# A change to a kernel

A Trainium2 kernel in raw Bass. Each change is traced through the code before it is run; then its result is given, and at the end why.

## The inputs

From the reference program:

~~~python
D_MODEL = 1024
BATCH = 1
SEQ = 1024
DEPTH = 1
CHUNK = 64
Q_BLOCK = 128
EPS = 1e-6
N_BRANCHES = 4
BRANCH_WIDTH = D_MODEL // 4
HEADS = 4
HEAD_DIM = BRANCH_WIDTH // HEADS
D_FF = 4 * D_MODEL
DN_DK = HEAD_DIM
DN_DV = HEAD_DIM
CONV_K = 4
MLA_NOPE = HEAD_DIM
MLA_ROPE = HEAD_DIM // 2
MLA_V = HEAD_DIM
MLA_Q_LORA = D_MODEL // 4
MLA_KV_LORA = D_MODEL // 8
ROPE_THETA = 10000.0
GLA_DK = HEAD_DIM // 2
GLA_DV = HEAD_DIM
GLA_RANK = 16
GLA_TAU = 16.0
FOX_DH = HEAD_DIM
IN_SIZES = (
    HEADS * (2 * DN_DK + DN_DV), HEADS * DN_DV, HEADS, HEADS,
    MLA_Q_LORA, MLA_KV_LORA, MLA_ROPE,
    HEADS * GLA_DK, HEADS * GLA_DK, HEADS * GLA_DV, HEADS * GLA_DV, GLA_RANK,
    HEADS * FOX_DH, HEADS * FOX_DH, HEADS * FOX_DH, HEADS,
)
IN_WIDTH = sum(IN_SIZES)
CTX_LEN = 256
GRID_W = 64
N_MIXERS = 4
BRANCH_W = D_MODEL // 2
MIX_W = N_MIXERS * BRANCH_W
HEAD_DIM_2 = 64
N_HEADS_A = BRANCH_W // HEAD_DIM_2
A_CONV = 4
RG_C = 8.0
B_CONV = 3
C_CONV = 31
N_IN_SLOTS = 11
def setup_inputs(seed=0):
    out = dict(first_inputs(seed))
    for name, value in second_inputs(seed + 1).items():
        if name != "x":
            out[name + "_2"] = value
    return out
def setup_inputs(seed=0):
    import zlib
    import numpy as np
    out = dict(_drawn_inputs(seed))
    spreads = {}
    factors = {'mla_q_norm': 5.526,
     'mla_kv_norm': 3.896,
     'ctx_2': 46.04,
     'mod_b_2': 3.359,
     'norm_g_2': 4.476,
     'a_br_2': 59.477,
     'a_bi_2': 42.465,
     'c_ln_g_2': 174.918,
     'c_ln_b_2': 200.0,
     'c_pw_b_2': 200.0,
     'd_b_2': 37.552,
     'd_scale_2': 8.0,
     'gla_gate_bias': 5.248,
     'c_ctx_2': 8.0}
    for name, (base, spread) in spreads.items():
        noise = np.random.default_rng([zlib.crc32(name.encode()), seed]).standard_normal(out[name].shape)
        drawn = base * np.exp(spread * noise) if base else spread * noise
        out[name] = jnp.asarray(drawn.astype(out[name].dtype))
    for name, factor in factors.items():
        out[name] = (out[name] * factor).astype(out[name].dtype)
    return out
~~~

## The kernel

This version passes the check below. Parts that the changes do not touch are left out, as marked.

~~~python
from contextlib import ExitStack
import numpy as np
import concourse.bass as bass
from concourse import mybir
F32 = mybir.dt.float32
F32R = mybir.dt.float32r
ALU = mybir.AluOpType
ACT = mybir.ActivationFunctionType
AX_X = mybir.AxisListType.X
P = 128
S = 1024
D = 1024
KT = D // P
HALF = 512
NH = S // HALF
BLK = S // P
HEADS, DH = 4, 64
CH = 64
GDK = 32
ROPE = 32
# ... lines 21 to 23 left out
GRID_W = 64
WINDOWS = (2, 4, 8, 16)
WK = 8
class Steps:
    def __init__(self, c, engine, spec):
        self.c, self.engine, self.sem, self.base = c, engine, c.steps[engine], c.base[engine]
        self.at, self.count, self.order, n = {}, {}, [], 0
        for item in spec:
            what, k = item if isinstance(item, tuple) else (item, 1)
            turns = (what,) if isinstance(what, str) else what
            for m, name in enumerate(turns):
                assert name not in self.at, name
                self.at[name], self.count[name] = (n + m + 1, len(turns)), k
            self.order += list(turns) * k
            n += k * len(turns)
        self.n, self.next = n, 0
    def place(self, name, k=None):
        k = self.count[name] - 1 if k is None else k
        assert 0 <= k < self.count[name], (name, k)
        return self.at[name][0] + k * self.at[name][1]
    def value(self, name, k=None, i=0):
        return i * self.n + (self.base + self.place(name, k))
    def value_before(self, name, i, k=None):
        assert self.base >= self.n
        return i * self.n + (self.base - self.n + self.place(name, k))
    def step(self, name):
        assert self.order[self.next] == name, (self.engine, self.order[self.next], name)
        self.next = (self.next + 1) % self.n
        return self.sem
    def end(self, iterations=1):
        assert self.next == 0, (self.engine, self.order[self.next])
        self.c.base[self.engine] = self.base + iterations * self.n
class Core:
    def __init__(self, nc, ctx):
        self.nc, self.ctx, self.used = nc, ctx, {}
# ... lines 59 to 71 left out
        self.psum = ctx.enter_context(nc.psum_tensor("psum", [P, 8, HALF], F32))
# ... lines 73 to 80 left out
    def sb(self, name, shape, dtype=F32, ctx=None, side="left"):
        self.used[name] = self.used.get(name, 0) + 1
        if self.used[name] > 1:
            name = f"{name}_{self.used[name]}"
        return (ctx or self.ctx).enter_context(self.nc.sbuf_tensor(name, shape, dtype,
                                                                    side=side))
# ... lines 87 to 261 left out
class EarlyGates:
# ... lines 263 to 272 left out
    def begin(self, n, hidden, bank, then=None):
# ... lines 274 to 277 left out
        self.n, self.hidden, self.bank, self.following = n, hidden, bank, then
# ... lines 279 to 307 left out
    def pe_program(self, pe):
        c, nc = self.c, self.nc
        for u in range(self.n):
            s = u % 2
            for h in range(NH):
                half = 2 * u + h
                bank = self.bank(half)
                for k in range(KT):
# ... lines 316 to 321 left out
                    at = slice(k * P, (k + 1) * P)
# ... lines 323 to 402 left out
        for name, (program, at) in self.programs.items():
# ... lines 404 to 425 left out
def bcast(ap, n):
    return ap.unsqueeze(2).broadcast_to([ap.shape[0], ap.shape[1], n])
def over_heads(ap, n=HEADS):
    return ap.unsqueeze(1).broadcast_to([ap.shape[0], n, ap.shape[1]])
def heads(ap, n=HEADS):
    return ap.rearrange("p (h m) -> p h m", h=n)
# ... lines 432 to 441 left out
    c.ident = c.sb("identity", [P, P])
# ... lines 443 to 445 left out
    dma, vecs = Steps(c, "dma", [("load", 48)]), Steps(c, "vec", [("eps", 2)])
# ... lines 447 to 461 left out
def norm_input(nc, c, t, hidden):
    with ExitStack() as ctx:
# ... lines 464 to 471 left out
        vecs = Steps(c, "vec", ["rstd", ("scaled", half), "rstd_1", ("scaled_1", half),
                                ("low", KT * NH)])
        pes = Steps(c, "pe", [("turned", KT * NH)])
# ... lines 475 to 479 left out
        with nc.Block() as block:
# ... lines 481 to 488 left out
            def _(a):
                for h in range(NH):
                    for b in range(half):
# ... lines 492 to 497 left out
                        at = half * h + b
# ... lines 499 to 515 left out
            def _(v):
# ... lines 517 to 525 left out
                for g in range(KT * NH):
                    h, k = g // KT, g % KT
                    v.wait_ge(act.sem, act.value("high", g))
                    cols = slice(h * HALF, (h + 1) * HALF)
# ... lines 530 to 558 left out
class Modulation:
# ... lines 560 to 562 left out
        self.row = c.sb("mod_row", [P, D], ctx=ctx)
        self.sums = c.sb("mod_sums", [P, 3 * KT, 2], ctx=ctx)
# ... lines 565 to 570 left out
        self.column, self.rows = self.COLUMNS[turn]
        self.act = Steps(c, "act", ["silu"] + [f"summed{n}" for n in self.rows])
        finish = ["mod", "scale", "times", "plus", "gate"] if turn == 2 else []
        self.vecs = Steps(c, "vec", [f"product{n}" for n in self.rows] + finish)
        self.act.end()
        self.vecs.end()
        self.before = list(self.turns)
# ... lines 578 to 587 left out
    def at(self, q):
# ... lines 589 to 610 left out
        c, nc, vecs, mod = self.c, self.nc, self.vecs, self.sums
# ... lines 612 to 624 left out
def tokens_to_channels(nc, c, o_tok, out_dram, early, portions, gate=None, gain=None, norm=False,
                       out=None, meanwhile=None):
    with ExitStack() as ctx:
# ... lines 628 to 634 left out
        vecs = Steps(c, "vec", (["sums", "rstd", "scaled"] if norm else []) + [("out", 4)])
        pes = Steps(c, "pe", [("turned", 4)])
# ... lines 637 to 639 left out
        with nc.Block() as block:
# ... lines 641 to 644 left out
                    a.wait_ge(vecs.sem, vecs.value("sums"))
# ... lines 646 to 651 left out
            def _(v):
# ... lines 653 to 663 left out
                for g in range(4):
                    t, h = g // 2, g % 2
                    cols = slice(h * HALF, (h + 1) * HALF)
# ... lines 667 to 671 left out
                    else:
                        nc.vector.tensor_copy(o[:, t, cols], c.psum[:, g, :]).then_inc(
# ... lines 674 to 700 left out
def channels_to_tokens(nc, c, src, dst):
    pes = Steps(c, "pe", [("turned", 4)])
    vecs = Steps(c, "vec", [("kept", 4)])
    with nc.Block() as block:
        @block.tensor
        def _(p):
            for g in range(4):
                for q in range(2):
                    for t in range(2):
                        mm = nc.tensor.transpose(
                            c.psum[:, g, (2 * q + t) * P:(2 * q + t + 1) * P],
                            src[:, t, (2 * g + q) * P:(2 * g + q + 1) * P], c.ident[:])
# ... lines 713 to 718 left out
                    dst[:, 2 * g:2 * g + 2, :].rearrange("p b n -> p (b n)"), c.psum[:, g, :]).then_inc(
                    vecs.step("kept"), 1)
# ... lines 721 to 727 stand in the diff
        o_tok = c.sb("dn_out_tokens", [P, BLK + 1, 256], ctx=ctx)
        with ExitStack() as inner:
# ... lines 730 to 736 stand in the diff
                        lambda half: 7 if 8 <= half < 25 else 6 + half % 2, (t["w_in"], 10, KT))
            delta_net_inputs(nc, c, t, proj, rows, g_tok, small, padded_rows, masks, select, early)
            delta_net_chunks(nc, c, t, proj, padded_rows, g_tok, o_tok, masks, select, early)
# ... lines 740 to 742 left out
def delta_net_inputs(nc, c, t, proj, rows, g_tok, small, padded_rows, masks, select, early):
    with ExitStack() as ctx:
# ... lines 745 to 754 left out
        vecs = Steps(c, "vec", ["zero", ("conv", 24), "rstd", "relu", "soft", "g", "gc", "to_end",
                                ("unit", 4), ("g_tok", 2)])
        pes = Steps(c, "pe", ["sums", ("spread", 4), ("turned", 2)])
# ... lines 758 to 764 left out
        with nc.Block() as block:
# ... lines 766 to 775 left out
            def _(a):
# ... lines 777 to 790 left out
                a.wait_ge(pes.sem, pes.value("sums"))
# ... lines 792 to 795 left out
                nc.scalar.activation(rows[0:4, :], small[0:4, 0, :], ACT.Sigmoid).then_inc(
# ... lines 797 to 810 left out
                nc.scalar.copy(rows[96:100, :], soft[gl, :]).then_inc(act.step("kept"), 1)
                nc.scalar.activation(rows[gl, :], soft[gl, :], ACT.Exp).then_inc(
                    act.step("decay"), 1)
                nc.scalar.activation(rows[64:68, :], small[gl, 0, :], ACT.Exp).then_inc(
# ... lines 815 to 817 left out
            def _(v):
# ... lines 819 to 853 left out
                nc.vector.tensor_tensor(
                    small[gl, 0, :].rearrange("p (n m) -> p n m", m=CH),
                    by_chunk[:, :, CH - 1:CH].broadcast_to([4, S // CH, CH]), by_chunk,
                    ALU.subtract).then_inc(vecs.step("to_end"), 1)
# ... lines 858 to 863 left out
                for g in range(2):
                    v.wait_ge(pes.sem, pes.value("turned", g))
                    nc.vector.tensor_copy(
                        g_tok[:, 4 * g:4 * g + 4, :],
                        heads(c.psum[:, 4 + g, :])[:, :, 96:100]).then_inc(vecs.step("g_tok"), 1)
# ... lines 869 to 901 left out
def place(h):
    return 2 * (h % 2) + h // 2
def by_parity(tile):
    return tile[:].rearrange("p (a m) n -> p a (m n)", a=2)
def delta_net_chunks(nc, c, t, proj, rows, g_tok, o_tok, masks, select, early):
    with ExitStack() as ctx:
        def sb(name, *shape):
            return c.sb("dn_" + name, [P, *shape], ctx=ctx)
        ks, qs, kb, kbe, kt, vb = (sb(n, 2, P) for n in
# ... lines 911 to 921 stand in the diff
        state, fading = sb("state", 2, P), sb("state_decayed", 2, P)
        levels = range(1, LEVELS)
        carried = {"pe": {1: "read0", 2: "add0", 3: "read1", 4: "add1"},
                   "vec": {n + 1: [f"{x}{n // 2}" for x in (("v_new", "fade"),
                                                            ("state_a", "state_b"))[n % 2]]
                           for n in range(4)}}
        pes = Steps(c, "pe", ["kk", "tok", "qk_odd"]
                    + sum([[f"a_inverse{n}"] + ([carried["pe"][n]] if n < 5 else ["next_rows"])
                           + ([f"grow{n}"] if n < 5 else []) + [f"grow_turned{n}"]
                           for n in levels], []) + ["uw"])
        first_spread, then_spread = ["k_beta", "diff", "upper"], ["lower", "v_beta", "q_decay",
                                                                  "k_tail", "k_beta_decay", "ends"]
        per_block = (["a_turned", "a", "a_level0", "inverse0", "a_level0t", "turned0", "qk_even",
                      "qk_odd"]
                     + sum([[f"inverse{n}", f"turned{n}"] + carried["vec"][n]
                            for n in levels[:-1]], []))
        a_spec, v_spec = ["k.0", "q.0"], [f"{n}.0" for n in first_spread + then_spread]
        for i in range(BLK):
            following = i + 1 < BLK
            a_spec += [f"{n}.{i}" for n in ("decay_turned", "decay", "keys_tok", "values_tok",
# ... lines 942 to 949 left out
        act, vecs = Steps(c, "act", a_spec), Steps(c, "vec", v_spec)
        def acted(name, i):
            return act.value(f"{name}.{i}")
        def made(name, i):
            return vecs.value(f"{name}.{i}")
# ... lines 955 to 957 left out
        ps = c.psum
        ends_view = lambda: ps[:, 0, 256:512].rearrange("p (a j n) -> p a j n", a=2, j=2)
        def hp(h):
            return slice(64 * (h % 2), 64 * (h % 2) + 64)
# ... lines 962 to 964 left out
        def out_at(to):
            return slice(256 + to.start, 256 + to.stop)
        def read(j, par):
            r = slice(CH * j, CH * j + CH)
            for pair in range(2):
                to = slice(pair * P, (pair + 1) * P)
                nc.tensor.matmul(ps[r, 6, to], w_ts[par][:, pair, r], state[:, pair, :],
                                 start=True, stop=True)
                last = nc.tensor.matmul(ps[r, 1, out_at(to)], qds[par][:, pair, r], state[:, pair, :],
                                        start=(pair == 0), stop=False, skip_group_check=True)
            return last
        def add(j, par):
            r = slice(CH * j, CH * j + CH)
            for pair in range(2):
                to = slice(pair * P, (pair + 1) * P)
                nc.tensor.matmul(ps[:, 6, 256 + pair * P:256 + (pair + 1) * P],
                                 toks[par][r, 256 + pair * P:256 + (pair + 1) * P],
# ... lines 982 to 988 stand in the diff
            r = slice(CH * j, CH * j + CH)
            return nc.vector.tensor_tensor(v_new[r, :], us[par][r, :], ps[r, 6, 0:256],
                                           ALU.subtract)
        def fade(j, par):
            return nc.vector.tensor_tensor(fading[:], state[:], bcast(all_ends[par][:, :, j], P),
                                           ALU.mult)
        def new_state(half):
            q = slice(64 * half, 64 * half + 64)
            new = ps[:, 6, 256:512].rearrange("p (a n) -> p a n", a=2)
            return nc.vector.tensor_tensor(state[q, :, q], fading[q, :, q], new[q, :, q], ALU.add)
        def spread_rows(cols):
            for n in range(6):
# ... lines 1001 to 1008 stand in the diff
        with nc.Block() as block:
            @block.sync
            def _(sp):
                early.sp(sp, e + PORTIONS * BLK)
            @block.gpsimd
            def _(g):
                for tile in (w_ts[1], toks[1], qds[1], qks[1], all_ends[1]):
# ... lines 1016 to 1018 left out
                def body(i, par):
                    for n in levels:
                        g.wait_ge(vecs.sem, made("a_turned", i))
                        if n == 1:
                            g.wait_ge(pes.sem, pes.value_before(f"a_inverse{LEVELS - 1}", i))
# ... lines 1024 to 1028 left out
            def _(a):
                def load(i):
                    cols = slice(i * P, (i + 1) * P)
                    if i:
                        a.wait_ge(pes.sem, pes.value("qk_odd", i=i - 1))
                    nc.scalar.copy(ks[:], proj[:, 2:4, cols]).then_inc(act.step(f"k.{i}"), 1)
                    nc.scalar.copy(qs[:], proj[:, 0:2, cols]).then_inc(act.step(f"q.{i}"), 1)
                def body(i, par):
                    early.act(a, e + PORTIONS * i)
                    a.wait_ge(vecs.sem, made("upper", i))
                    nc.scalar.activation(dec_t[:], dec_t[:], ACT.Exp).then_inc(
                        act.step(f"decay_turned.{i}"), 1)
                    a.wait_ge(vecs.sem, made("lower", i))
                    nc.scalar.activation(dec[:], dec[:], ACT.Exp, scale=-1.0).then_inc(
                        act.step(f"decay.{i}"), 1)
                    a.wait_ge(pes.sem, pes.value("tok", i=i))
                    nc.scalar.copy(toks[par][:], ps[:, 0, :]).then_inc(
                        act.step(f"keys_tok.{i}"), 1)
                    nc.scalar.copy(vb_tok[:], ps[:, 1, 0:256]).then_inc(
                        act.step(f"values_tok.{i}"), 1)
                    for n in levels:
                        if n == LEVELS - 1:
                            a.wait_ge(pes.sem, pes.value("add1", i=i))
# ... lines 1052 to 1058 stand in the diff
                        if n == 2 and i + 1 < BLK:
                            load(i + 1)
                load(0)
                blocks(a, body)
                early.act(a, e + PORTIONS * BLK)
            @block.vector
            def _(v):
                v.wait_ge(pool.sem, pool.base)
                v.wait_ge(pes.sem, pes.base)
                v.wait_ge(first_rows, 1)
                tt = nc.vector.tensor_tensor
                rows_by = lambda bank, n: ps[:, bank, n * 256:n * 256 + 256].rearrange(
                    "p (a n) -> p a n", a=2)
                beta, decay, tail = rows_by(0, 0), rows_by(0, 1), rows_by(1, 0)
                def spread_first(i):
                    if i:
                        v.wait_ge(pes.sem, pes.value("next_rows", i=i - 1))
# ... lines 1076 to 1082 stand in the diff
                        vecs.step(f"upper.{i}"), 1)
                def spread_rest(i):
                    cols, par = slice(i * P, (i + 1) * P), i % 2
                    tt(dec[:], dec[:], over_heads(masks[:, 1, :]), ALU.add).then_inc(
                        vecs.step(f"lower.{i}"), 1)
                    tt(vb[:], proj[:, 4:6, cols], beta, ALU.mult).then_inc(
                        vecs.step(f"v_beta.{i}"), 1)
                    tt(qds[par][:], qs[:], decay, ALU.mult).then_inc(
                        vecs.step(f"q_decay.{i}"), 1)
                    tt(kt[:], ks[:], tail, ALU.mult).then_inc(vecs.step(f"k_tail.{i}"), 1)
                    v.wait_ge(vecs.sem, made("k_beta", i))
                    tt(kbe[:], kb[:], decay, ALU.mult).then_inc(
                        vecs.step(f"k_beta_decay.{i}"), 1)
                    nc.vector.tensor_copy(all_ends[par][:],
                                          ends_view()[:, :, :, CH - 1]).then_inc(
                        vecs.step(f"ends.{i}"), 1)
                spread_first(0)
                spread_rest(0)
                def body(i, par):
# ... lines 1102 to 1136 stand in the diff
                        if n == 2:
                            early.dve(v, e + PORTIONS * i)
                        j = (n - 1) // 2
                        if n % 2:
                            v.wait_ge(pes.sem, pes.value(f"read{j}", i=i))
                            new_values(j, before).then_inc(vecs.step(f"v_new{j}.{i}"), 1)
                            fade(j, before).then_inc(vecs.step(f"fade{j}.{i}"), 1)
                        else:
                            v.wait_ge(pes.sem, pes.value(f"add{j}", i=i))
                            v.wait_ge(vecs.sem, made(f"fade{j}", i))
                            new_state(0).then_inc(vecs.step(f"state_a{j}.{i}"), 1)
                            new_state(1).then_inc(vecs.step(f"state_b{j}.{i}"), 1)
                    if i + 1 < BLK:
                        spread_rest(i + 1)
                    v.wait_ge(pes.sem, pes.value("uw", i=i))
                    nc.vector.tensor_copy(
                        w_ts[par][:], ps[:, 3, 256:512].rearrange("p (a n) -> p a n", a=2)).then_inc(
                        vecs.step(f"w.{i}"), 1)
                    nc.vector.tensor_copy(us[par][:], ps[:, 3, 0:256]).then_inc(vecs.step(f"u.{i}"), 1)
                blocks(v, body)
                early.dve(v, e + PORTIONS * BLK)
            @block.tensor
            def _(p):
                mm = nc.tensor.matmul
                spread_rows(slice(0, P)).then_inc(first_rows, 1)
                def body(i, par):
                    before = 1 - par
                    tok = toks[par]
                    g = e + PORTIONS * i
                    early.pe(p, g + 1)
                    p.wait_ge(act.sem, acted("q", i))
                    p.wait_ge(vecs.sem, made("k_beta", i))
                    for h in (1, 3, 0, 2):
# ... lines 1170 to 1182 stand in the diff
                    for n, src in enumerate((kbe, kt, vb)):
                        for pair in range(2):
                            q = 2 * n + pair
                            last = nc.tensor.transpose(ps[:, q // 4, (q % 4) * P:(q % 4 + 1) * P],
                                                       src[:, pair, :], c.ident[:])
# ... lines 1188 to 1195 stand in the diff
                        p.wait_ge(pool.sem, pool.value(f"level{n}", i=i))
# ... lines 1197 to 1205 stand in the diff
                            if j:
                                p.wait_ge(vecs.sem, made("state_b0", i))
                            else:
                                p.wait_ge(act.sem, acted("values_tok", i))
                            read(j, before).then_inc(pes.step(f"read{j}"), 1)
                        elif n < LEVELS - 1:
                            p.wait_ge(vecs.sem, made(f"v_new{j}", i))
# ... lines 1213 to 1241 stand in the diff
            s.end(BLK)
        act.end()
        vecs.end()
        pes = Steps(c, "pe", ["read0", "add0", "read1", "add1"])
        vecs = Steps(c, "vec", ["v_new0", "fade0", "state_a0", "state_b0", "v_new1"])
        act = Steps(c, "act", ["out"])
        par = (BLK - 1) % 2
        e = early.take(6)
        with nc.Block() as block:
            @block.tensor
            def _(p):
                read(0, par).then_inc(pes.step("read0"), 1)
                early.pe(p, e + 2)
                p.wait_ge(vecs.sem, vecs.value("v_new0"))
                add(0, par).then_inc(pes.step("add0"), 1)
                early.pe(p, e + 4)
                p.wait_ge(vecs.sem, vecs.value("state_b0"))
                read(1, par).then_inc(pes.step("read1"), 1)
                early.pe(p, e + 6)
                p.wait_ge(vecs.sem, vecs.value("v_new1"))
                add(1, par).then_inc(pes.step("add1"), 1)
            @block.vector
            def _(v):
                v.wait_ge(pes.sem, pes.value("read0"))
                new_values(0, par).then_inc(vecs.step("v_new0"), 1)
                fade(0, par).then_inc(vecs.step("fade0"), 1)
# ... lines 1268 to 1272 left out
                new_values(1, par).then_inc(vecs.step("v_new1"), 1)
            @block.scalar
            def _(a):
                a.wait_ge(pes.sem, pes.value("add1"))
                nc.scalar.copy(o_tok[:, BLK, :], ps[:, 1, 256:512]).then_inc(act.step("out"), 1)
# ... lines 1278 to 1297 left out
def gated_linear_inputs(nc, c, t, proj, small, q_in, k_in, k_tail, ends, early):
    with ExitStack() as ctx:
# ... lines 1300 to 1304 left out
        vecs = Steps(c, "vec", ["neg", "log", "sum", "to_end", "ends", "q_in", "k_in", "k_tail"])
        pes = Steps(c, "pe", ["gate"])
# ... lines 1307 to 1310 left out
        with nc.Block() as block:
# ... lines 1312 to 1339 left out
                a.wait_ge(vecs.sem, vecs.value("sum"))
# ... lines 1341 to 1349 left out
            def _(v):
# ... lines 1351 to 1362 left out
                v.wait_ge(vecs.sem, vecs.value("sum"))
                chunks = b[:].rearrange("p (n m) -> p n m", m=CH)
# ... lines 1365 to 1368 left out
                v.wait_ge(act.sem, act.value("grow"))
# ... lines 1370 to 1385 left out
def gated_linear_chunks(nc, c, t, q_in, k_in, k_tail, ends, v_tok, o_tok, early):
    with ExitStack() as ctx:
        def sb(name, *shape):
            return c.sb("gla_" + name, [P, *shape], ctx=ctx)
        masks = sb("masks", P + 256)
        qb, kb, tb, vb = sb("q_block", P), sb("k_block", P), sb("tail_block", P), sb("v_block", 256)
# ... lines 1392 to 1394 left out
        vecs = Steps(c, "vec", ["k", "tail", "attn", "tail_tok", "added0", "state0", "added1",
                                "state1"])
        pes = Steps(c, "pe", ["attn", "turned", "kv0", "kv1", "read0", "read1", "out"])
# ... lines 1398 to 1401 left out
        ps = c.psum
        e = early.take(KT * BLK)
        with nc.Block() as block:
# ... lines 1405 to 1454 left out
            def _(p):
                p.wait_ge(c.steps["pool"], z0 + 1)
                for i in range(BLK):
# ... lines 1458 to 1487 left out
                    for h in range(HEADS):
                        to = slice(64 * h, 64 * h + 64)
# ... lines 1490 to 1508 left out
def latent_inputs(nc, c, t, latent, small, q, k, v_tok, early):
    with ExitStack() as ctx:
# ... lines 1511 to 1519 left out
        vecs = Steps(c, "vec", ["pe_cos", "pe_sin", "pe", ("rstd", 2), ("unit", 3),
                                (("cos", "sin", "rot"), HEADS), ("v", 4)])
        pes = Steps(c, "pe", [("sums", 2), ("k", 2), ("q", HEADS), ("v", 4)])
# ... lines 1523 to 1526 left out
        with nc.Block() as block:
# ... lines 1528 to 1540 left out
                    a.wait_ge(pes.sem, pes.value("sums", n))
# ... lines 1542 to 1604 left out
            def _(p):
                mm = nc.tensor.matmul
                p.wait_ge(act.sem, act.value("square"))
                for h in range(NH):
                    cols = slice(h * HALF, (h + 1) * HALF)
# ... lines 1610 to 1680 left out
        vecs = Steps(c, "vec", ["neg", "log", "sum"])
# ... lines 1682 to 1721 left out
                a.wait_ge(vecs.sem, vecs.value("sum"))
# ... lines 1723 to 1754 left out
        sums = c.sb("attention_sums", [P, BLK * HEADS], ctx=ctx)
# ... lines 1756 to 1771 left out
        pes, act = Steps(c, "pe", pe_spec), Steps(c, "act", act_spec)
        vecs = Steps(c, "vec", vec_spec)
# ... lines 1774 to 1776 left out
        ends, at = [], 0
# ... lines 1778 to 1900 left out
        vecs = Steps(c, "vec", [("low", 4)])
# ... lines 1902 to 1950 left out
    act, vecs = Steps(c, "act", [("high", n)]), Steps(c, "vec", [("low", n)])
# ... lines 1952 to 1974 left out
    def __init__(self, nc, c, tiles, dst, order=None, wait=None):
        self.nc, self.c, self.tiles, self.dst, self.wait = nc, c, tiles, dst, wait
        self.order = order or list(range(len(tiles)))
        self.act = Steps(c, "act", [f"high{k}" for k in self.order])
        self.vecs = Steps(c, "vec", [f"low{k}" for k in self.order])
# ... lines 1980 to 2021 left out
    vecs = Steps(c, "vec", ["zero"])
# ... lines 2023 to 2047 left out
        vecs = Steps(c, "vec", ["rstd1"] + adds + ([] if defer else ["rstd2"]) + tail)
# ... lines 2049 to 2051 left out
        pes = Steps(c, "pe", ["sum1"] + order)
        ps = c.psum
# ... lines 2054 to 2178 left out
        at = slice(n * HALF, (n + 1) * HALF) if tokens else slice(n * KT // 2, (n + 1) * KT // 2)
        to, src = (x[:, :, at], source[:, :, at]) if tokens else (x[:, at, :], source[:, at, :])
# ... lines 2181 to 2205 left out
        def copy(dve, u, s, result, act_count, dve_count, q, j):
            nc.vector.tensor_copy(one(y, u), result).then_inc(c.dve_done, 1)
        modulation = Modulation(nc, c, t, sq, ctx)
        vecs = Steps(c, "vec", ["rstd"])
# ... lines 2210 to 2269 left out
PAD = 3
# ... lines 2271 to 2282 left out
        vecs = Steps(c, "vec", ["rstd", ("scaled", 2), ("low", KT)])
        pes = Steps(c, "pe", [("turned", KT)])
# ... lines 2285 to 2345 left out
        def sb(name, *shape):
            return c.sb("lru_" + name, [P, *shape], ctx=ctx)
# ... lines 2348 to 2355 left out
        ys = sb("sum", 2, S)
# ... lines 2357 to 2361 left out
        before = dict(zip(groups[1:], groups))
# ... lines 2363 to 2381 left out
        act, vecs = Steps(c, "act", a_spec), Steps(c, "vec", v_spec)
        pes = Steps(c, "pe", [f"{kind}{n}" for n in tag for kind in ("r", "ig")])
# ... lines 2384 to 2611 left out
        vecs = Steps(c, "vec", names[0:22] + ["cv"] + names[22:24] + ["left", "right"]
                     + names[24:27] + ["b", "out"] + names[27:])
        acts = Steps(c, "act", ["centre", "mid"])
        b, x, val, gate = (z[:, n, :] for n in range(4))
        stt, tt = nc.vector.scalar_tensor_tensor, nc.vector.tensor_tensor
# ... lines 2617 to 2688 left out
        vecs = Steps(c, "vec", [("centred", MIX), "rstd", ("normed", MIX)])
        pes = Steps(c, "pe", ["mean", "variance"])
# ... lines 2691 to 2735 left out
        act, vecs = Steps(c, "act", [("silu", MIX), ("high", MIX)]), Steps(c, "vec", [("low", MIX)])
# ... lines 2737 to 2778 left out
class Pooling:
    def __init__(self, nc, c, t, tiles, ctx):
        self.nc, self.c, self.t, self.tiles = nc, c, t, tiles
        self.rows, self.edge = S // GRID_W, max(WINDOWS) // 2
# ... lines 2783 to 2791 left out
        self.vecs = Steps(c, "vec", spec + ["bias3", "out3"])
        self.pes = Steps(c, "pe", [("product", MIX)])
# ... lines 2794 to 2815 left out
    def on_dve(self, v, q, j):
        g, tt, tall, wide = q // 2, self.nc.vector.tensor_tensor, self.tall, self.wide
# ... lines 2818 to 2823 left out
        if q % 2 == 0:
            self.do(v, f"in{g}", self.nc.vector.tensor_copy(
                tall[:, 0, self.edge:self.edge + self.rows, :], grid))
            for k in range(g + 1):
                step, n = 2 ** k, self.rows + win - 2 ** (k + 1)
                a, b = (tall[:, src, first + x:first + x + n, :] for x in (0, step))
                if k == g:
                    to = wide[:, 0, :, self.edge:self.edge + GRID_W]
                else:
                    to = tall[:, 1 + k % 2, first:first + n, :]
# ... lines 2834 to 2864 left out
def mixer_out(nc, c, t, y, tiles, x, x_ctx, final_ctx, gate):
    def copy(dve, u, s, result, act_count, dve_count, q, j):
        nc.vector.tensor_copy(one(y, u), result).then_inc(c.dve_done, 1)
# ... lines 2868 to 2926 left out
def final_norm(nc, c, t, y, x, total):
    with ExitStack() as ctx:
        sums, rstd = c.sb("final_sums", [1, S], ctx=ctx), c.sb("final_rstd", [P, BLK], ctx=ctx)
# ... lines 2930 to 2937 left out
        with nc.Block() as block:
# ... lines 2939 to 2969 left out
            def _(v):
# ... lines 2971 to 2976 left out
                for b in range(1, BLK, 2):
                    v.wait_ge(pes.sem, turned(b))
                    nc.vector.tensor_scalar(y[:, b, :], c.banks(2 * (b % 3)), rstd[:, b:b + 1],
                                            None, ALU.mult).then_inc(vecs.step("rows"), 1)
# ... lines 2981 to 3029 left out
def unit_columns():
# ... lines 3031 to 3033 left out
    at = dict(zip(names, np.cumsum((0, *sizes))[:-1]))
# ... lines 3035 to 3058 left out
def constants():
    i = np.arange(P)
    row, col = i[:, None], i[None, :]
    chunk = row // CH == col // CH
    f = np.float32
    squares = np.stack([row == col, np.ones((P, P))]).astype(f)
# ... lines 3065 to 3067 left out
    masks = [np.where(chunk & (col >= row), 0, -1e30), np.where(chunk & (col <= row), 0, 1e30)]
    for level in range(LEVELS):
# ... lines 3070 to 3075 stand in the diff
            for half in range(2):
                select[32 * kind + place(2 * pair + half), 2 * kind + pair, 64 * half:64 * half + 64] = 1
    for h in range(HEADS):
        select[96 + h, 6 + h, :] = 1
    out = {
# ... lines 3081 to 3083 left out
        "dn_masks": np.ascontiguousarray(np.stack(masks).astype(f).transpose(1, 0, 2)),
# ... lines 3085 to 3088 left out
    inv = (1.0 / (f(10000.0) ** (np.arange(0, ROPE, 2, dtype=f) / f(ROPE)))).astype(f)
# ... lines 3090 to 3110 left out
def lay_out(inputs):
# ... lines 3112 to 3171 left out
    cols = np.concatenate([h * (DH + ROPE) + head for h in range(HEADS)])
# ... lines 3173 to 3187 left out
~~~

## The check

Each version is built for the chip and then run in the instruction-level simulator with its race detector on. The run must end, and the outputs must be finite and agree with the reference within bounds. A version can fail by a data race, a semaphore race, a deadlock, NaN or inf, wrong values, a read of memory that it has not written, or a refusal by the build. The simulator fills memory that was never written with NaN and refuses most reads of bytes that still belong to an earlier tile. The race detector takes semaphore waits and drains, with what follows from them, as order. Queue order serves between TensorE's matmuls and transposes, except in the row-tile case below; on another engine it does not order a compute instruction's write after an earlier compute instruction's read, whatever the distance. It also counts as data races, when nothing orders them, two engines on one PSUM bank and 32-partition quadrant, reads included; two matmuls from different row tiles of one tiling mode into one bank and quadrant; and two Pool instructions in which different Q7 cores both read or both write the same 16 partitions, the cores being counted from each operand's start partition. A wait on an engine's compute instruction covers its earlier compute instructions. Most reads of SBUF or PSUM bytes last written under another tensor's name are refused, padding included.

## Change 1, to the kernel above

~~~diff
--- before.py
+++ after.py
@@ -721,7 +721,7 @@
     pes.end()
     vecs.end()
 LEVELS = 6
-DN_MASKS = 9
+DN_MASKS = 10
 def delta_net(nc, c, t, hidden, small, early):
     with ExitStack() as ctx:
         proj = c.sb("dn_projected", [P, 8, S], ctx=ctx)
@@ -730,7 +730,7 @@
             padded_rows = c.sb("dn_rows", [P, S + P], ctx=inner)
             rows = padded_rows[:, 0:S]
             g_tok = c.sb("dn_decay_tokens", [P, BLK, HEADS], ctx=inner)
-            masks = c.sb("dn_masks", [P, DN_MASKS, P], ctx=inner)
+            masks = c.sb("dn_masks", [P, DN_MASKS, CH], ctx=inner)
             select = c.sb("dn_row_selectors", [P, 10, P], ctx=inner)
             project(nc, c, t["w_in"], 2, 8, hidden, proj, early.then())
             early.begin(14, hidden,
@@ -911,11 +911,14 @@
                                    ("k", "q", "k_beta", "k_beta_decay", "k_tail", "v_beta"))
         twice = lambda *a: (sb(*a), sb(*a))
         qds, all_ends, qks = twice("q_decay", 2, P), twice("chunk_decay", 2, 2), \
-            twice("qk_turned", HEADS, P)
-        dec_t, dec = sb("decay_turned", HEADS, P), sb("decay", HEADS, P)
-        a_t, a_0 = sb("a_turned", HEADS, P), sb("a", HEADS, P)
-        a_lev = sb("a_levels_turned", LEVELS - 1, HEADS * P)
-        inv, inv_t = sb("inverse", HEADS, P), sb("inverse_turned", HEADS, P)
+            twice("qk_turned", HEADS, CH)
+        dec_t, dec = sb("decay_turned", HEADS, CH), sb("decay", HEADS, CH)
+        a_t, a_0 = sb("a_turned", HEADS, CH), sb("a", HEADS, CH)
+        a_lev = sb("a_levels_turned", LEVELS - 1, HEADS * CH)
+        inv, inv_t = sb("inverse", HEADS, CH), sb("inverse_turned", HEADS, CH)
+        all_heads = HEADS * CH
+        chunks = [slice(CH * j, CH * j + CH) for j in range(2)]
+        one_head = lambda h: slice(CH * h, CH * h + CH)
         prod = a_0
         toks, vb_tok = twice("keys_by_token", HEADS * P), sb("values_by_token", 256)
         w_ts, us, v_new = twice("w_turned", 2, P), twice("u", 256), sb("v_new", 256)
@@ -982,7 +985,7 @@
                                  v_new[r, to], start=True, stop=True)
             for h in range(HEADS):
                 to = slice(64 * h, 64 * h + 64)
-                last = nc.tensor.matmul(ps[r, 1, out_at(to)], qks[par][r, place(h), r], v_new[r, to],
+                last = nc.tensor.matmul(ps[r, 1, out_at(to)], qks[par][r, place(h), :], v_new[r, to],
                                         start=False, stop=(h == HEADS - 1), skip_group_check=True)
             return last
         def new_values(j, par):
@@ -1001,8 +1004,10 @@
                 nc.tensor.matmul(ps[:, n // 4, (n % 4) * P:(n % 4 + 1) * P], select[:, n, :],
                                  rows[:, cols], start=True, stop=True)
             for h in range(HEADS):
-                last = nc.tensor.matmul(ps[:, 2, h * P:(h + 1) * P], select[:, 6 + h, :],
-                                        rows[:, cols], start=True, stop=True)
+                for j, r in enumerate(chunks):
+                    last = nc.tensor.matmul(ps[r, 2, one_head(h)], select[:, 6 + h, r],
+                                            rows[:, cols.start + CH * j:cols.start + CH * j + CH],
+                                            start=True, stop=True)
             return last
         first_rows = c.sem("dn_first_rows_spread")
         e = early.take(PORTIONS * BLK)
@@ -1052,7 +1057,7 @@
                             nc.scalar.copy(o_tok[:, i, :], ps[:, 1, 256:512]).then_inc(
                                 act.step(f"out.{i}"), 1)
                         a.wait_ge(pes.sem, pes.value(f"a_inverse{n}", i=i))
-                        nc.scalar.copy(prod[:], heads(ps[:, 3, :])).then_inc(
+                        nc.scalar.copy(prod[:], heads(ps[:, 3, 0:all_heads])).then_inc(
                             act.step(f"a_inverse{n}.{i}"), 1)
                         if n == 1:
                             early.act(a, e + PORTIONS * i + KT)
@@ -1076,7 +1081,7 @@
                     v.wait_ge(act.sem, acted("q", i))
                     tt(kb[:], ks[:], beta, ALU.mult).then_inc(vecs.step(f"k_beta.{i}"), 1)
                     gi = g_tok[:, i, :]
-                    tt(dec[:], heads(ps[:, 2, :]), bcast(gi, P), ALU.subtract).then_inc(
+                    tt(dec[:], heads(ps[:, 2, 0:all_heads]), bcast(gi, CH), ALU.subtract).then_inc(
                         vecs.step(f"diff.{i}"), 1)
                     v.wait_ge(vecs.sem, made("diff", i))
                     tt(dec_t[:], dec[:], over_heads(masks[:, 0, :]), ALU.add).then_inc(
@@ -1102,35 +1107,35 @@
                     before, qk = 1 - par, qks[par]
                     v.wait_ge(pes.sem, pes.value("kk", i=i))
                     v.wait_ge(act.sem, acted("decay", i))
-                    tt(by_parity(a_t), ps[:, 3:6:2, 0:256], by_parity(dec_t),
+                    tt(by_parity(a_t), ps[:, 3:6:2, 0:P], by_parity(dec_t),
                        ALU.mult).then_inc(vecs.step(f"a_turned.{i}"), 1)
-                    tt(by_parity(a_0), ps[:, 3:6:2, 256:512], by_parity(dec),
+                    tt(by_parity(a_0), ps[:, 3:6:2, P:2 * P], by_parity(dec),
                        ALU.mult).then_inc(vecs.step(f"a.{i}"), 1)
                     v.wait_ge(vecs.sem, made("a", i))
                     tt(a_0[:], a_0[:], over_heads(masks[:, 2, :]), ALU.mult).then_inc(
                         vecs.step(f"a_level0.{i}"), 1)
                     v.wait_ge(vecs.sem, made("a_level0", i))
-                    tt(inv[:], over_heads(c.ident[:]), a_0[:], ALU.subtract).then_inc(
+                    tt(inv[:], over_heads(masks[:, DN_MASKS - 1, :]), a_0[:], ALU.subtract).then_inc(
                         vecs.step(f"inverse0.{i}"), 1)
                     tt(inv_t[:], a_t[:], over_heads(masks[:, 3, :]),
                        ALU.mult).then_inc(vecs.step(f"a_level0t.{i}"), 1)
                     v.wait_ge(vecs.sem, made("a_level0t", i))
-                    tt(inv_t[:], over_heads(c.ident[:]), inv_t[:],
+                    tt(inv_t[:], over_heads(masks[:, DN_MASKS - 1, :]), inv_t[:],
                        ALU.subtract).then_inc(vecs.step(f"turned0.{i}"), 1)
-                    tt(by_parity(qk)[:, 0, :], ps[:, 4, 0:256],
+                    tt(by_parity(qk)[:, 0, :], ps[:, 4, 0:P],
                        by_parity(dec_t)[:, 0, :], ALU.mult).then_inc(vecs.step(f"qk_even.{i}"), 1)
                     v.wait_ge(pes.sem, pes.value("qk_odd", i=i))
-                    tt(by_parity(qk)[:, 1, :], ps[:, 2, 0:256],
+                    tt(by_parity(qk)[:, 1, :], ps[:, 2, 0:P],
                        by_parity(dec_t)[:, 1, :], ALU.mult).then_inc(vecs.step(f"qk_odd.{i}"), 1)
                     for n in levels:
                         if n < LEVELS - 1:
                             v.wait_ge(pes.sem, pes.value(f"grow{n}", i=i))
-                            tt(inv[:], inv[:], heads(ps[:, 4, :]),
+                            tt(inv[:], inv[:], heads(ps[:, 4, 0:all_heads]),
                                ALU.subtract).then_inc(vecs.step(f"inverse{n}.{i}"), 1)
                         elif i + 1 < BLK:
                             spread_first(i + 1)
                         v.wait_ge(pes.sem, pes.value(f"grow_turned{n}", i=i))
-                        tt(inv_t[:], inv_t[:], heads(ps[:, 5, :]),
+                        tt(inv_t[:], inv_t[:], heads(ps[:, 5, 0:all_heads]),
                            ALU.subtract).then_inc(vecs.step(f"turned{n}.{i}"), 1)
                         if n == LEVELS - 1:
                             break
@@ -1170,13 +1175,15 @@
                         if h == 0 and i:
                             p.wait_ge(vecs.sem, made("u", i - 1))
                         bank, m = 3 + 2 * (h % 2), h // 2
-                        to, to_2 = slice(m * P, (m + 1) * P), slice(256 + m * P, 384 + m * P)
-                        if h % 2 == 0:
-                            mm(ps[:, 4, to], ks[hp(h), m, :], qs[hp(h), m, :], start=True,
+                        to, to_2 = one_head(m), one_head(2 + m)
+                        for r in chunks:
+                            if h % 2 == 0:
+                                mm(ps[r, 4, to], ks[hp(h), m, r], qs[hp(h), m, r], start=True,
+                                   stop=True)
+                            mm(ps[r, bank, to], ks[hp(h), m, r], kb[hp(h), m, r], start=True,
                                stop=True)
-                        mm(ps[:, bank, to], ks[hp(h), m, :], kb[hp(h), m, :], start=True, stop=True)
-                        last = mm(ps[:, bank, to_2], kb[hp(h), m, :], ks[hp(h), m, :],
-                                  start=True, stop=True)
+                            last = mm(ps[r, bank, to_2], kb[hp(h), m, r], ks[hp(h), m, r],
+                                      start=True, stop=True)
                     last.then_inc(pes.step("kk"), 1)
                     early.pe(p, g + 2)
                     p.wait_ge(vecs.sem, made("ends", i))
@@ -1188,8 +1195,9 @@
                     last.then_inc(pes.step("tok"), 1)
                     p.wait_ge(vecs.sem, made("diff", i))
                     for m in range(2):
-                        last = mm(ps[:, 2, m * P:(m + 1) * P], ks[hp(1), m, :], qs[hp(1), m, :],
-                                  start=True, stop=True)
+                        for r in chunks:
+                            last = mm(ps[r, 2, one_head(m)], ks[hp(1), m, r], qs[hp(1), m, r],
+                                      start=True, stop=True)
                     last.then_inc(pes.step("qk_odd"), 1)
                     early.pe(p, g + 6)
                     for n in levels:
@@ -1197,9 +1205,9 @@
                         p.wait_ge(vecs.sem,
                                   made(f"inverse{n - 1}", i))
                         for h in range(HEADS):
-                            last = mm(ps[:, 3, h * P:(h + 1) * P],
-                                      a_lev[:, n - 1, h * P:(h + 1) * P], inv[:, h, :], start=True,
-                                      stop=True)
+                            for r in chunks:
+                                last = mm(ps[r, 3, one_head(h)], a_lev[r, n - 1, one_head(h)],
+                                          inv[r, h, :], start=True, stop=True)
                         last.then_inc(pes.step(f"a_inverse{n}"), 1)
                         j = (n - 1) // 2
                         if n < LEVELS - 1 and n % 2:
@@ -1213,29 +1221,32 @@
                             add(j, before).then_inc(pes.step(f"add{j}"), 1)
                         else:
                             p.wait_ge(act.sem, acted("out", i))
-                            spread_rows(bass.ds((i + 1) * P, P)).then_inc(
+                            spread_rows(slice((i + 1) * P, (i + 2) * P)).then_inc(
                                 pes.step("next_rows"), 1)
                         early.pe(p, g + 5 + 2 * n)
                         p.wait_ge(act.sem, acted(f"a_inverse{n}", i))
                         p.wait_ge(vecs.sem, made("qk_even" if n == 1 else f"turned{n - 1}", i))
                         if n < LEVELS - 1:
                             for h in range(HEADS):
-                                last = mm(ps[:, 4, h * P:(h + 1) * P], inv_t[:, h, :],
-                                          prod[:, h, :], start=True, stop=True)
+                                for r in chunks:
+                                    last = mm(ps[r, 4, one_head(h)], inv_t[r, h, :],
+                                              prod[r, h, :], start=True, stop=True)
                             last.then_inc(pes.step(f"grow{n}"), 1)
                         for h in range(HEADS):
-                            last = mm(ps[:, 5, h * P:(h + 1) * P], prod[:, h, :], inv_t[:, h, :],
-                                      start=True, stop=True)
+                            for r in chunks:
+                                last = mm(ps[r, 5, one_head(h)], prod[r, h, :], inv_t[r, h, :],
+                                          start=True, stop=True)
                         last.then_inc(pes.step(f"grow_turned{n}"), 1)
                         early.pe(p, g + 6 + 2 * n)
                     p.wait_ge(vecs.sem, made(f"turned{LEVELS - 1}", i))
                     p.wait_ge(act.sem, acted("values_tok", i))
                     for h in range(HEADS):
-                        mm(ps[:, 3, 64 * h:64 * h + 64], inv_t[:, place(h), :],
-                           vb_tok[:, 64 * h:64 * h + 64], start=True, stop=True)
-                        last = mm(ps[hp(h), 3, 256 + P * (h // 2):256 + P * (h // 2) + P],
-                                  tok[:, 64 * h:64 * h + 64], inv_t[:, place(h), :],
-                                  start=True, stop=True)
+                        for j, r in enumerate(chunks):
+                            mm(ps[r, 3, one_head(h)], inv_t[r, place(h), :],
+                               vb_tok[r, one_head(h)], start=True, stop=True)
+                            at = 256 + P * (h // 2) + CH * j
+                            last = mm(ps[hp(h), 3, at:at + CH], tok[r, one_head(h)],
+                                      inv_t[r, place(h), :], start=True, stop=True)
                     last.then_inc(pes.step("uw"), 1)
                 blocks(p, body)
         for s in (pes, pool):
@@ -3070,6 +3081,8 @@
         b = 2 ** level
         m = (row // (2 * b) == col // (2 * b)) & (row // b % 2 == 1) & (col // b % 2 == 0)
         masks += [m, m.T] if level == 0 else [m.T]
+    masks += [row == col]
+    masks = [np.concatenate([m[:CH, :CH], m[CH:, CH:]]) for m in masks]
     select = np.zeros((P, 10, P), f)
     for kind in range(3):
         for pair in range(2):
~~~

### Trace

1. The diff, hunk by hunk.
- `DN_MASKS` 9 to 10; SBUF `masks` becomes [128, 10, 64].
- `qks`, `dec_t`, `dec`, `a_t`, `a_0` (also `prod`), `inv`, `inv_t` become [128, 4, 64]; `a_lev` [128, 5, 256]. New helpers `all_heads` = 256, `chunks` = 0:64 and 64:128, `one_head`.
- `add`: the stationary operand is `qks[par][r, place(h), :]`.
- `spread_rows`: bank 2 is written per head and chunk.
- ACT: `prod` is copied from `ps[:, 3, 0:256]`.
- DVE `diff`: reads `ps[:, 2, 0:256]`, broadcast over 64.
- DVE body: narrower reads of banks 2 to 5; `masks[:, 9, :]` replaces `c.ident`.
- PE `kk`: per-chunk matmuls into banks 3, 4, 5.
- PE `qk_odd`: per chunk into bank 2.
- PE `a_inverse`: per chunk into bank 3.
- PE: `bass.ds` becomes a Python slice; `grow` (bank 4), `grow_turned` (bank 5) and `uw` (bank 3) go per chunk.
- `constants`: identity mask appended, masks folded to [128, 64].
No semaphore step or wait is added or removed.

2. Masks. The list holds 2 entries, plus 2 for level 0, plus 5 for levels 1 to 5, which is 9. `row == col` makes 10, at index 9 = `DN_MASKS - 1`. The largest block is `2 * b` = 64 at level 5, so every level mask lives inside the diagonal 64 by 64 blocks and the fold loses nothing of them. After `transpose(1, 0, 2)` the array is [128, 10, 64], equal to the tile. The DRAM declaration, the load of `dn_masks`, the Pool `level{n}` instruction and the Pool memsets are left out.

3. Shapes on DVE. `by_parity(a_t)` is [128, 2, 128], and `ps[:, 3:6:2, 0:P]` is banks 3 and 5, [128, 2, 128]. For h = 1: bank 5, m = 0, `to` = 0:64, `to_2` = 128:192. For h = 3: bank 5, 64:128 and 192:256. For h = 0 and 2 the same columns in bank 3. So columns 0:128 hold `a_turned` and 128:256 hold `a`, as read. Both chunks cover partitions 0 to 127, so no unwritten byte is read. `ps[:, 4, 0:P]` and `ps[:, 2, 0:P]` match `by_parity(qk)[:, a, :]`, 128 wide.

4. `spread_rows`. Is `cols.start` defined? Both calls now pass slices: `slice(0, P)` and `slice((i + 1) * P, (i + 2) * P)`. The kernel already tests `if n == 2 and i + 1 < BLK` in Python, so `i` is an integer. At i = 7 the columns are 1024:1152, inside `padded_rows` of width S + P = 1152. `select[:, 6 + h, r]` starts at partition 0 with 128 rows, so these matmuls share one row tile and differ only in column tile. The Trainium skill, "PSUM — Partial Sum Buffer", allows different column tiles on one bank with disjoint partitions. The value written at `ps[r, 2, one_head(h)]` is the decay of the chunk's 64 tokens, which `diff` expects.

5. `kk` and `qk_odd`. The operands start at `hp(h)`: row tile 64 for h = 1, 3 and row tile 0 for h = 0, 2. Bank 5 gets only row tile 64; banks 3 and 4 get only row tile 0; bank 2 in `qk_odd` gets only `hp(1)`. The tiling mode is now 64 by 64, so earlier writers in that mode matter. Bank 5, partitions 0:64, was last written from row tile 0 by `grow_turned5` of block i − 1. `p.wait_ge(vecs.sem, made(f"turned{LEVELS - 1}", i))` stands between, and that DVE step waited for `grow_turned5`. Bank 3, partitions 64:128, was last written from row tile 64 by `uw`. `made("u", i - 1)` is waited at h = 0, and `u` followed `pes.value("uw", i=i)`. Bank 4, partitions 64:128, had row tile 64 from `grow4`, which precedes that same `uw` wait chain. These are ordered.

6. `a_inverse`, `grow`, `grow_turned`. Chunk 0 uses row tile 0 and writes partitions 0:64 (quadrants 0, 1). Chunk 1 uses row tile 64 and writes 64:128 (quadrants 2, 3). Each quadrant sees one row tile within the group. Against `kk`: `grow1` writes bank 4 quadrants 2, 3 from row tile 64 after `kk` wrote them from row tile 0. The wait `made("qk_even", i)` covers it, since DVE waited for `kk` first. `a_inverse1` waits `made("inverse0", i)`; `grow_turned1` follows the `qk_even` wait. The products are the diagonal blocks of the former block-diagonal products, so the values agree.

7. `uw`. The loop holds two matmuls per (h, j), both into bank 3, both with K = 64 rows from `r` and M = 64 columns. The first, `mm(ps[r, 3, one_head(h)], inv_t[r, place(h), :], vb_tok[r, one_head(h)])`, has row tile `r` and output partitions `r`. The second, `mm(ps[hp(h), 3, at:at + CH], tok[r, one_head(h)], inv_t[r, place(h), :])`, has row tile `r` and output partitions `hp(h)`. By hand for h = 0, `hp(0)` = 0:64:
- j = 0, first: row tile 0, partitions 0:64, columns 0:64.
- j = 0, second: row tile 0, partitions 0:64, columns 256:320.
- j = 1, first: row tile 64, partitions 64:128, columns 0:64.
- j = 1, second: row tile 64, partitions 0:64, columns 320:384.
For h = 1, `hp(1)` = 64:128: j = 0 writes partitions 64:128, columns 256:320, from row tile 0, right after row tile 64 wrote those quadrants. For h = 3, `at` = 384 and 448, the same pattern.
Is anything between these matmuls? No wait or drain stands inside the loop; the only increment is `last.then_inc(pes.step("uw"), 1)`. The same page of the Trainium skill states that different row tiles may not access one bank at once, that software must synchronise them, and that disjoint columns of one bank and quadrant still collide. Before the change these matmuls had K = 128 and a single row tile. Now bank 3, quadrants 0 and 1, is written from row tiles 0 and 64 of one 64 by 64 mode with only queue order, which the check does not accept across row tiles.

8. `add` and `read`. `qks[par][r, place(h), :]` is [64, 64], the block that `[r, place(h), r]` gave before. In `add`, bank 1 partitions `r` get row tile `r`. The `start` flags are unchanged. All the new matmuls have `start=True, stop=True`; bank 1 is not touched by them, so its open accumulation does not lose its bits. SBUF use only shrinks.

9. Weighing. Shapes, indices and values agree in steps 2 to 6 and 8, and the cross-group row-tile changes are closed by waits. The operands start at partitions 0 or 64, which match the tile positions, so no refusal follows from the printed lines. Step 7 is certain on every schedule and is met in block 0, at the fourth matmul of `uw`. The forecast is a data race: a PSUM bank conflict between row tiles in bank 3.

Verdict before the run: it fails with a data race (chance of passing: 5 in 100).

### Result

The version failed with a data race.

~~~text
PsumBankConflict: PSUM bank conflict (core 0): PE WRITE(psum) and the earlier PE WRITE(psum) both use PSUM bank 3, partitions 0-31, and nothing orders them: the earlier instruction is PE instruction #1000 and engine PE is only synchronized with PE instructions through #995. PSUM collision: two Tensor Engine matmuls from different row tiles (stationary operands at SBUF partitions 0 and 64, tiling mode 64x64) write the same PSUM bank quadrant (partitions 0-63 and 0-63) without ordering. The PE array runs different row tiles of one tiling mode concurrently; on trn2 this is NRT error 1004 (PSUM_COLLISION) at 4 or more fp32 columns per matmul and silently wrong sums at 1-2 columns.
Prior Instruction I-2421 :  PE Matmult out=[dt.float32@psum_set+1792:[[4096, 64], [1, 64]]] in=[dt.float32@dn_inverse_turned_set:[[256, 64], [1, 64]], dt.float32@dn_keys_by_token_set:[[512, 64], [1, 64]]] start_tensor_calc=True stop_tensor_calc=True tile_size=(64, 64) tile_position=(0, 0) 
Current Instruction I-2423 :  PE Matmult out=[dt.float32@psum_set+1856:[[4096, 64], [1, 64]]] in=[dt.float32@dn_inverse_turned_set+16384:[[256, 64], [1, 64]], dt.float32@dn_keys_by_token_set+32768:[[512, 64], [1, 64]]] start_tensor_calc=True stop_tensor_calc=True tile_size=(64, 64) tile_position=(64, 0) 
~~~

## Trying a fix

Step 7 found it: I-2421 is the h = 0, j = 0 `tok` matmul from row tile 0, I-2423 the j = 1 one from row tile 64, both on bank 3, partitions 0-63. A repair can make PE wait for its row-tile-0 completion; separate banks would change readers too.

~~~diff
--- before.py
+++ after.py
@@ -1011,4 +1011,5 @@
             return last
         first_rows = c.sem("dn_first_rows_spread")
+        first_chunk = c.sem("dn_first_chunk_done")
         e = early.take(PORTIONS * BLK)
         with nc.Block() as block:
@@ -1241,6 +1242,6 @@
                     p.wait_ge(vecs.sem, made(f"turned{LEVELS - 1}", i))
                     p.wait_ge(act.sem, acted("values_tok", i))
-                    for h in range(HEADS):
-                        for j, r in enumerate(chunks):
+                    for j, r in enumerate(chunks):
+                        for h in range(HEADS):
                             mm(ps[r, 3, one_head(h)], inv_t[r, place(h), :],
                                vb_tok[r, one_head(h)], start=True, stop=True)
@@ -1248,4 +1249,7 @@
                             last = mm(ps[hp(h), 3, at:at + CH], tok[r, one_head(h)],
                                       inv_t[r, place(h), :], start=True, stop=True)
+                        if j == 0:
+                            last.then_inc(first_chunk, 1)
+                            p.wait_ge(first_chunk, i + 1)
                     last.then_inc(pes.step("uw"), 1)
                 blocks(p, body)
~~~

All eight row-tile-0 matmuls now come first, and PE waits for the last before any from row tile 64. The semaphore rises once per block and reaches `i + 1`, so no deadlock follows, and the `pes` counts stay. Later users of bank 3 wait for `u`. The remaining risks are one more semaphore and left-out Pool or early lines that a later block exercises; both look small. Chance of passing: 86 in 100.

The patched version passed the check.

The run confirms that one wait per block between the two row tiles satisfies the check in all eight blocks; it was not run on a chip. The patch cures the fault: PE now waits for completion where only queue order stood. It gives up the overlap of chunk 0's matmuls with chunk 1's, and spends a semaphore, but keeps the whole change.

## Why change 1 failed

The rule comes from the Trainium skill, "PSUM — Partial Sum Buffer": different row tiles of one tiling mode writing one bank and quadrant need software order, even at disjoint columns. In the earlier kernel these matmuls read all 128 partitions as one row tile, so queue order protected them.

A chip would be harmed: at 64 fp32 columns, the message and the skill both give error 1004 when the writes overlap.

The trace in hindsight. The forecast before the first run was right, and step 7 decided it.

Step 2 left the `dn_masks` load and the Pool instructions to left-out lines, and step 4 inferred an integer `i` without seeing `blocks`. The failing version stopped in block 0, so its run tested neither the waits on block i − 1 in step 5 nor the agreement of values. The pass of the patched version, which leaves those lines as they were, bears both out under the check. The h = 1 and h = 3 collisions of step 7 are closed by the same wait as the one for h = 0.

To carry over. When a K = 128 matmul is split into pieces on several row tiles, list the operand start partition, bank and output partitions of each piece. Where the output partitions follow a different index than the operand rows, two row tiles of one tiling mode can meet in one bank and quadrant, and they then need separate banks or quadrants, or a wait or an explicit drain between them.
